# A change to a kernel

A Trainium2 kernel in Tile. Each change is traced through the code before it is run; then its result is given, and at the end why.

## The inputs

From the reference program:

~~~python
D_MODEL = 1024
BATCH = 1
SEQ = 1024
DEPTH = 1
GRID_W = 64
N_Q_HEADS = 16
N_KV_HEADS = 4
HEAD_DIM = 64
ROPE_THETA = 10000.0
Q_BLOCK = 128
SSD_EXPAND = 2
D_INNER = SSD_EXPAND * D_MODEL
SSD_HEAD_DIM = 64
N_SSD_HEADS = D_INNER // SSD_HEAD_DIM
N_SSD_GROUPS = 4
D_STATE = 128
D_CONV = 5
CHUNK = 128
D_FF = 4 * D_MODEL
EPS = 1e-6
ATTN_Q_DIM = N_Q_HEADS * HEAD_DIM
ATTN_KV_DIM = N_KV_HEADS * HEAD_DIM
CONV_DIM = D_INNER + 2 * N_SSD_GROUPS * D_STATE
D_IN_PROJ = ATTN_Q_DIM + 2 * ATTN_KV_DIM + CONV_DIM + D_INNER + 2 * N_SSD_HEADS + 2 * D_MODEL
kernel_name = "hybrid_gqa_ssd_griffin_merge_block"
_drawn_inputs = setup_inputs
def setup_inputs(seed: int = 0) -> dict:
    key = jax.random.key(seed)
    ks = jax.random.split(key, 20)
    f32 = jnp.float32
    L = DEPTH
    nrm = lambda k, shape, s: jax.random.normal(k, shape, f32) * s
    x = jax.random.normal(ks[0], (BATCH, SEQ, D_MODEL), f32)
    c = jax.random.normal(ks[1], (BATCH, D_MODEL), f32)
    w_ada = nrm(ks[2], (L, D_MODEL, 6 * D_MODEL), 0.5 * D_MODEL ** -0.5)
    b_ada = nrm(ks[3], (L, 6 * D_MODEL), 0.02)
    norm1_w = 1.0 + nrm(ks[4], (L, D_MODEL), 0.02)
    norm2_w = 1.0 + nrm(ks[5], (L, D_MODEL), 0.02)
    w_in = nrm(ks[6], (L, D_MODEL, D_IN_PROJ), D_MODEL ** -0.5)
    q_norm_w = 1.0 + nrm(ks[7], (L, HEAD_DIM), 0.02)
    k_norm_w = 1.0 + nrm(ks[8], (L, HEAD_DIM), 0.02)
    conv_w = nrm(ks[9], (L, D_CONV, CONV_DIM), D_CONV ** -0.5)
    conv_b = nrm(ks[10], (L, CONV_DIM), 0.02)
    A_log = jnp.log(jax.random.uniform(ks[11], (L, 2, N_SSD_HEADS), f32, 1.0, 16.0))
    dt0 = jnp.exp(jax.random.uniform(ks[12], (L, 2, N_SSD_HEADS), f32, np.log(1e-3), np.log(1e-1)))
    dt_bias = dt0 + jnp.log(-jnp.expm1(-dt0))
    ssd_D = 1.0 + nrm(ks[13], (L, N_SSD_HEADS), 0.02)
    ssd_norm_w = 1.0 + nrm(ks[14], (L, D_INNER), 0.02)
    w_attn_out = nrm(ks[15], (L, ATTN_Q_DIM, D_MODEL), ATTN_Q_DIM ** -0.5)
    w_ssd_out = nrm(ks[16], (L, D_INNER, D_MODEL), D_INNER ** -0.5)
    w_o = nrm(ks[17], (L, D_MODEL, D_MODEL), D_MODEL ** -0.5)
    w_mlp1 = nrm(ks[18], (L, D_MODEL, D_FF), D_MODEL ** -0.5)
    w_mlp2 = nrm(ks[19], (L, D_FF, D_MODEL), D_FF ** -0.5)
    return {"x": x, "c": c, "w_ada": w_ada, "b_ada": b_ada, "norm1_w": norm1_w, "norm2_w": norm2_w,
            "w_in": w_in, "q_norm_w": q_norm_w, "k_norm_w": k_norm_w, "conv_w": conv_w, "conv_b": conv_b,
            "A_log": A_log, "dt_bias": dt_bias, "ssd_D": ssd_D, "ssd_norm_w": ssd_norm_w,
            "w_attn_out": w_attn_out, "w_ssd_out": w_ssd_out, "w_o": w_o,
            "w_mlp1": w_mlp1, "w_mlp2": w_mlp2}
def setup_inputs(seed=0):
    import zlib
    import numpy as np
    out = dict(_drawn_inputs(seed))
    spreads = {}
    factors = {'norm1_w': 8.0,
     'norm2_w': 6.209,
     'q_norm_w': 8.0,
     'k_norm_w': 8.0,
     'conv_b': 27.682,
     'ssd_D': 64.0,
     'ssd_norm_w': 30.634}
    for name, (base, spread) in spreads.items():
        noise = np.random.default_rng([zlib.crc32(name.encode()), seed]).standard_normal(out[name].shape)
        drawn = base * np.exp(spread * noise) if base else spread * noise
        out[name] = __import__('jax').numpy.asarray(drawn.astype(out[name].dtype))
    for name, factor in factors.items():
        out[name] = (out[name] * factor).astype(out[name].dtype)
    return out
~~~

## The kernel

This version passes the check below. Parts that the changes do not touch are left out, as marked.

~~~python
from contextlib import ExitStack
import numpy as np
import concourse.bass as bass
import concourse.tile as tile
from concourse import mybir
from concourse._compat import with_exitstack
F32 = mybir.dt.float32
F32R = mybir.dt.float32r
BF16 = mybir.dt.bfloat16
AF = mybir.ActivationFunctionType
ALU = mybir.AluOpType
AX = mybir.AxisListType
PSUM = bass.MemoryType.PSUM
DRAM = bass.MemoryType.DRAM
P = 128
S = 1024
D = 1024
NT = S // P
KT = D // P
NH = 16
NKV = 4
HD = 64
DI = 2048
NSH = 32
NG = 4
DFF = 4096
EPS = 1e-6
OFF_K, OFF_V, OFF_X, OFF_B, OFF_C = 1024, 1280, 1536, 3584, 4096
OFF_Z, OFF_DT, OFF_G = 4608, 6656, 6720
QKV_N = 400
LEAD2 = 0
ZEARLY = 2
DT0, DTS = 12, 5
MSTEP = 2
L2 = 2
L0 = 18
HELD = 2
LOG = (1, 3)
NPRE = 5
GPOS = (2, 5, 8, 11, 16)
KR = 4
RING = 16
LA = 2
LA0 = 2
CE = ("GG", "GG", "GG", "GG")
CACC = 3
PADS = 4
YC = 1.7
PSX = 4
# ... lines 50 to 56 stand in the diff
def weave(tc, *streams, lead=0):
    st = [[g, float(total), 0.0, i] for i, (g, total) in enumerate(streams)]
    while st:
        for s in sorted(st, key=lambda e: e[2] / e[1]):
            try:
                if s[3] == 0 and lead:
                    with tc.high_priority(offset=lead):
                        cost = next(s[0])
                else:
                    cost = next(s[0])
            except StopIteration:
                st.remove(s)
                break
            if cost is not None:
                s[2] += cost
                break
        else:
            raise RuntimeError("no stream can go on")
def drain(g):
    for _ in g:
        pass
@with_exitstack
def block(ctx: ExitStack, tc: tile.TileContext, ia, out, upto=99, dbg=None):
    nc = tc.nc
    V, A, G, T = nc.vector, nc.scalar, nc.gpsimd, nc.tensor
    dma = nc.sync.dma_start
    adma = nc.scalar.dma_start
    x_in = ia["x"][0]
    w_ada, w_in = ia["w_ada"][0], ia["w_in"][0]
    w_ao, w_so, w_o = ia["w_attn_out"][0], ia["w_ssd_out"][0], ia["w_o"][0]
    w1, w2 = ia["w_mlp1"][0], ia["w_mlp2"][0]
    b_ada = ia["b_ada"][0]
    dp = ctx.enter_context(tc.tile_pool(name="dram", bufs=1, space=DRAM))
    def dram(name, shape):
        return dp.tile(shape, F32, name=name, tag=name)
    q1_d = [dram(f"q1_{h}", [P, S]) for h in range(NH)]
    k1_d = [dram(f"k1_{g}", [P, S]) for g in range(NKV)]
    k2_d = [dram(f"k2_{g}", [P, S]) for g in range(NKV)]
    v1_d = [dram(f"v1_{g}", [P, NT, P]) for g in range(NKV)]
    av_d = [dram(f"av_{t}", [P, S]) for t in range(NH // 2)]
    rz_d = dram("rz", [NH, S])
    xb_d = [dram(f"xb_{g}", [P, NT, 640]) for g in range(NG)]
    bc_d = [dram(f"bc_{g}", [P, 2, S]) for g in range(NG)]
    z_d = [dram(f"z_{g}", [P, NT, 512]) for g in range(NG)]
    gt_d = [dram(f"gt_{t}", [P, S]) for t in range(16)]
    a_d = [dram(f"a_{t}", [P, S]) for t in range(8)]
    s_d = [dram(f"s_{t}", [P, S]) for t in range(8)]
    pb_d = [[dram(f"pb_{g}_{c}", [P, 512]) for c in range(7)] for g in range(NG)]
    cr_d = [dram(f"cr_{d}", [4, 256, P]) for d in range(2)]
    cn_d = [dram(f"cn_{d}", [28, 64, P]) for d in range(2)]
    y_d = [dram(f"y_{g}", [P, 4, S]) for g in range(NG)]
    g_d = [dram(f"g_{i}", [D]) for i in range(2)]
    r_d = [[dram(f"r_{p}_{b}", [P, 512]) for b in range(7)] for p in range(DFF // P // 2)]
    h12_d = [[dram(f"h12_{q}_{j}", [P, 512]) for j in range(KT // 2)] for q in range(2)]
    x1_d = [dram(f"x1_{t}", [P, D]) for t in range(NT)]
    cp = ctx.enter_context(tc.tile_pool(name="const", bufs=1))
    masks = cp.tile([P, 5, P], F32, name="masks")
    dma(masks[:, 0], ia["masks"][:, 0])
    ident, GT, LT, LE, GE = (masks[:, i, :] for i in range(5))
    ones = cp.tile([P, P], F32, name="ones")
    V.memset(ones, 1.0)
    cwT = cp.tile([P, 120], F32, name="cwT")
    vecT = cp.tile([P, 104], F32, name="vecT")
    CB0, N1, N2, SN, BA = 0, 24, 32, 40, 56
    sc = cp.tile([P, 8], F32, name="sc")
    modc = cp.tile([P, 4, 8], F32, name="modc")
    s1 = cp.tile([P, 8], F32, name="s1")
    s2 = cp.tile([P, 8], F32, name="s2")
    scs = ExitStack()
    sp = scs.enter_context(tc.tile_pool(name="scan", bufs=1, side="right"))
    dt = sp.tile([P, NT, 64], F32, name="dt")
    dec = {k: sp.tile([P, NT, NSH], F32, name=k) for k in ("ef", "eb", "sf", "sb", "cf", "cb")}
    ssq = cp.tile([P, NT, NG], F32, name="ssq")
    def bc(ap, shape):
        return ap.to_broadcast(shape)
    def tt(e, o, a, b, op):
        e.tensor_tensor(out=o, in0=a, in1=b, op=op)
    def rstd(pool, y, ss, n, k, e=V):
        v = pool.tile([P, 64], F32, name="rs_v", tag="rs_v", bufs=2)[:, :k]
        t = pool.tile([P, 64], F32, name="rs_t", tag="rs_t", bufs=2)[:, :k]
        e.tensor_scalar(out=v, in0=ss, scalar1=1.0 / n, scalar2=EPS, op0=ALU.mult, op1=ALU.add)
        A.activation(y, v, AF.Abs_reciprocal_sqrt)
        tt(e, t, v, y, ALU.mult)
        tt(e, t, t, y, ALU.mult)
        e.tensor_scalar(out=t, in0=t, scalar1=-0.5, scalar2=1.5, op0=ALU.mult, op1=ALU.add)
        tt(e, y, y, t, ALU.mult)
    def split(hi, lo, src, e_hi=None, e_lo=None):
        (e_hi or A.copy)(hi, src)
        tt(e_lo or V, lo, src, hi.bitcast(F32), ALU.subtract)
    act = ctx.enter_context(tc.tile_pool(name="act", bufs=1))
# ... lines 147 to 172 stand in the diff
                for k in range(KT):
                    T.matmul(ps, hi[:, k], ahi[k][half], start=k == 0, stop=False)
# ... lines 175 to 180 stand in the diff
        for k in range(KT):
            wt = pool.tile([P, D], F32, name="wada", tag="wada", bufs=bufs)
            dma(wt, w_ada[k * P:(k + 1) * P, sl * D:(sl + 1) * D])
            if k == 0:
                V.tensor_scalar(out=acc, in0=wt, scalar1=sc[:, 0:1], scalar2=None, op0=ALU.mult)
            else:
                V.scalar_tensor_tensor(out=acc, in0=wt, scalar=sc[:, k:k + 1], in1=acc, op0=ALU.mult, op1=ALU.add)
            yield 1
        return acc
    def mod_col(acc, sl, mi, ps):
        for j in range(8):
            T.matmul(ps[:, j:j + 1], acc[:, j * P:(j + 1) * P], ones[:, 0:1], start=True, stop=True)
        tt(V, modc[:, mi], ps[:, 0:8], vecT[:, BA + sl * 8:BA + sl * 8 + 8], ALU.add)
    def scale_col(dst, mi, n0):
        V.scalar_tensor_tensor(out=dst, in0=modc[:, mi], scalar=1.0, in1=vecT[:, n0:n0 + 8], op0=ALU.add, op1=ALU.mult)
    hhi, hlo = act_tiles("h", KT)
    tws = ExitStack()
    twp = tws.enter_context(tc.tile_pool(name="tw", bufs=1, side="right", reuse_waits="tile"))
    def load_tw(n, srcs, e_lo=None):
        raw = twp.tile([P, 2, 512], F32, name="traw", tag="traw", bufs=2)
        c0 = 0
        for src in srcs:
            w = src.shape[1]
            dma(raw[:, :, c0:c0 + w], src.rearrange("(k p) c -> p k c", p=P))
            c0 += w
        hi = twp.tile([P, 2, 512], F32R, name="twh", tag="twh", bufs=5)
        lo = twp.tile([P, 2, 512], F32R, name="twl", tag="twl", bufs=5)
        split(hi[:, :, :n], lo[:, :, :n], raw[:, :, :n], e_lo=e_lo)
        return hi, lo
    def qkv_loads(g, e_lo=None):
        return [lambda kh=kh: load_tw(QKV_N, [w_in[kh * 256:(kh + 1) * 256, o:o + n] for o, n in (
            (256 * g, 256), (OFF_K + 64 * g, 64), (OFF_V + 64 * g, 64), (OFF_DT + 16 * g, 16))], e_lo) for kh in range(4)]
    psqs = ExitStack()
    psq = psqs.enter_context(tc.tile_pool(name="psq", bufs=1, space=PSUM, side="right", reuse_waits="tile"))
    with tc.tile_pool(name="p0", bufs=1) as p0, tc.tile_pool(name="ps0", bufs=1, space=PSUM) as ps0:
        rows = p0.tile([120, P], F32, name="rows1")
        rows2 = p0.tile([104, P], F32, name="rows2")
        crow = p0.tile([8, P], F32, name="crow")
        dma(crow, ia["c"][0].rearrange("(t p) -> t p", p=P))
        ps = ps0.tile([P, 512], F32, name="psv", tag="psv", bufs=2)
        T.transpose(ps[:, :8], crow, ident[:8, :8])
        A.activation(sc, ps[:, :8], AF.Silu)
        def load_rows():
            for r0, nm in ((BA, "b_ada"), (N1, "norm1_w"), (CB0, "conv_b"), (N2, "norm2_w"), (SN, "ssd_norm_w")):
                src = ia[nm][0].rearrange("(t p) -> t p", p=P)
                dma(rows2[r0:r0 + src.shape[0], :], src)
            ps = ps0.tile([P, 512], F32, name="psv", tag="psv", bufs=2)
            T.transpose(ps[:, :104], rows2, ident[:104, :104])
            V.tensor_copy(vecT, ps[:, :104])
        xs, xT = {}, {}
        ss = p0.tile([P, 8], F32, name="ss")
        rs = p0.tile([P, 8], F32, name="rs")
        def x_load(t):
            xs[t] = p0.tile([P, D], F32, name="xs", tag="xs", bufs=4)
            dma(xs[t], x_in[t * P:(t + 1) * P, :])
            junk = p0.tile([P, D], BF16, name="junk", tag="junk", bufs=1)
            A.activation(junk, xs[t], AF.Square, accum_out=ss[:, t:t + 1])
        def x_unit(half):
            h4 = slice(half * 4, half * 4 + 4)
            rstd(p0, rs[:, h4], ss[:, h4], D, 4, G)
            for t in range(half * 4, half * 4 + 4):
                if half and t % 2:
                    V.tensor_scalar(out=xs[t], in0=xs[t], scalar1=rs[:, t:t + 1], scalar2=None, op0=ALU.mult)
                else:
                    A.activation(xs[t], xs[t], AF.Copy, scale=rs[:, t:t + 1])
        def x_turn(half, k):
            ps = ps0.tile([P, 512], F32, name="pst", tag="pst", bufs=2)
            for t in range(4):
                T.transpose(ps[:, t * P:(t + 1) * P], xs[half * 4 + t][:, k * P:(k + 1) * P], ident)
            return ps
        def x_mod(half, turned):
            for k in range(KT):
                src = turned(k)
                hi, lo = hhi[k][half], hlo[k][half]
                A.activation(hi, src, AF.Identity, scale=s1[:, k:k + 1], bias=modc[:, 0, k:k + 1])
                if k % 2 == 0:
                    fb = p0.tile([P, D], F32, name="xf", tag="macc", bufs=2)
                f = fb[:, (k % 2) * 512:(k % 2 + 1) * 512]
                V.tensor_scalar(out=f, in0=src, scalar1=s1[:, k:k + 1], scalar2=modc[:, 0, k:k + 1], op0=ALU.mult, op1=ALU.add)
                late.append((G if k % 4 in LOG else V, lo, f, hi.bitcast(F32), ALU.subtract))
                while len(late) > 1:
                    tt(*late.pop(0))
            tt(*late.pop(0))
        late = []
# ... lines 265 to 278 left out
        with tc.manual_schedule(engines={mybir.EngineType.SP, mybir.EngineType.DVE}):
            def first_half(n):
                if n <= 4:
                    x_load(n - 1)
                if n == 4:
                    x_unit(0)
                    for k in range(KT):
# ... lines 286 to 307 left out
    if upto <= 0:
        return dict(hhi=hhi, hlo=hlo, s1=s1)
    def gemm_tm(psp, tag, bufs, n, loads, evac, nxt_loads, first=None):
        w = first or [f() for f in loads]
        nxt = []
        for t in range(NT):
# ... lines 314 to 316 left out
            ps = psp.tile([P, 512], F32, name=tag, tag=tag, bufs=bufs)
            o = ps[:, :n]
            for k in range(KT):
                hi, lo = w[k // 2]
                T.matmul(o, hhi[k][half][:, sl], hi[:, k % 2, :n], start=k == 0, stop=False)
                T.matmul(o, hhi[k][half][:, sl], lo[:, k % 2, :n], start=False, stop=False)
                T.matmul(o, hlo[k][half][:, sl], hi[:, k % 2, :n], start=False, stop=k == KT - 1)
                if k % 2:
                    yield 6 * n / 2400.0
            evac(t, o)
        return nxt
    def z_loads(g):
        return [lambda kh=kh: load_tw(512, [w_in[kh * 256:(kh + 1) * 256, OFF_Z + g * 512:OFF_Z + (g + 1) * 512]])
                for kh in range(4)]
    def z_evac(g):
        def evac(t, ps):
# ... lines 333 to 335 left out
        return evac
    def mod_stream(pool, psum, part):
        for sl, mi, gt in ((3, 2, None), (4, 3, None), (2, None, g_d[0]), (5, None, g_d[1]))[2 * part:2 * part + 2]:
            acc = yield from mod_acc(pool, sl, bufs=2, mb=1)
            if gt is None:
                mod_col(acc, sl, mi, psum())
            else:
                row = pool.tile([1, D], F32, name="grow", tag="wada", bufs=2)
                dma(row, b_ada[sl * D:(sl + 1) * D].unsqueeze(0))
                for hf in range(2):
                    ns = slice(hf * 512, (hf + 1) * 512)
# ... lines 347 to 353 left out
    with tc.tile_pool(name="p1", bufs=1, reuse_waits="tile") as p1, \
            tc.tile_pool(name="ps1", bufs=1, space=PSUM, reuse_waits="tile") as ps1:
        with tc.manual_schedule(engines={mybir.EngineType.SP}):
# ... lines 357 to 378 left out
        def qkv_post(g, half, raw):
            t0 = half * 4
            sq = p1.tile([P, 4, 5, HD], F32, name="sq", tag="sq", bufs=1)
            A.activation(sq, raw[:, :, 0:320].rearrange("p t (h d) -> p t h d", h=5), AF.Square)
# ... lines 383 to 387 left out
            tt(V, qn, raw[:, :, 0:320].rearrange("p t (h d) -> p t h d", h=5),
# ... lines 389 to 402 left out
            split(va[:, :, 0:HD], va[:, :, HD:P], raw[:, :, 320:384])
            V.tensor_copy(dtraw[:, t0:t0 + 4, 16 * g:16 * g + 16], raw[:, :, 384:400])
# ... lines 405 to 421 left out
        def run_todo(after):
            if todo and todo[0][0] <= after:
                todo.pop(0)[1]()
# ... lines 425 to 433 left out
        for g in range(NKV):
            raws = {}
            def evac(t, ps):
                half = t // 4
                if t % 4 == 0:
                    raws[half] = p1.tile([P, 4, QKV_N], F32, name="qkvr", tag="qkvr", bufs=2)
                A.copy(raws[half][:, t % 4], ps)
                if t % 4 == 3:
                    for j, f in enumerate(qkv_post(g, half, raws[half])):
                        todo.append((clock[0] + 21 + 2 * j, f))
            first = pump(gemm_tm(psq, "psq", 4, QKV_N, qkv_loads(g), evac,
                                 qkv_loads(g + 1) if g + 1 < NKV else z_loads(0), first))
        def dt_stream():
# ... lines 447 to 477 left out
            for nm, m, h0 in (("ef", LE, 0), ("sf", GT, 0), ("cf", ones, 0), ("eb", GE, 32), ("sb", LT, 32), ("cb", ones, 32)):
                if nm in ("ef", "eb"):
                    d = int(nm == "eb")
                    cs = p1.tile([P, 2, 2, 256], F32R, name="cs", tag="t1", bufs=1)
                    for b in range(2):
                        ps = ps1.tile([P, 512], F32, name="psd", tag="psd", bufs=2)
                        T.matmul(ps[:, :256], m, a2[:, b, :, h0:h0 + 32], start=True, stop=True)
                        src = ps[:, :256].rearrange("p (c g h) -> p h c g", c=NT, h=4)
                        hv, lv = (cs[:, b, q].rearrange("p (h c g) -> p h c g", h=4, c=NT) for q in range(2))
                        split(hv, lv, src)
# ... lines 488 to 534 left out
        while todo:
            todo.pop(0)[1]()
    if upto <= 1:
        return dict(dt=dt, dec=dec, q1_d=q1_d, k1_d=k1_d, k2_d=k2_d, v1_d=v1_d)
    wp = ctx.enter_context(tc.tile_pool(name="wp", bufs=2, reuse_waits="tile"))
    HK = KT // 2
# ... lines 541 to 546 left out
    def w1_op(src, e_hi=None, e_lo=None):
        hi, lo = op_slot()
        split(hi, lo, src, e_hi, e_lo)
# ... lines 550 to 561 left out
    with tc.tile_pool(name="p1m", bufs=1, reuse_waits="tile") as p1m, tc.tile_pool(name="ps1m", bufs=1, space=PSUM) as ps1m:
# ... lines 563 to 568 left out
        with tc.manual_schedule(engines={mybir.EngineType.PE}):
# ... lines 570 to 573 left out
    H11, H12, H21, H22 = ([(hhi[k + j][h], hlo[k + j][h]) for j in range(HK)] for k, h in ((0, 0), (0, 1), (HK, 0), (HK, 1)))
# ... lines 575 to 604 left out
    with tc.tile_pool(name="p2", bufs=1, reuse_waits="tile") as p2, \
# ... lines 606 to 608 left out
        def conv(i, pad):
            acc = accs.pop() if accs else acc_tile()
# ... lines 611 to 620 left out
            late.append(lambda: to_tokens(i, acc))
        late = []
        def to_tokens(i, y):
            st = p2.tile([P, NT, P], F32, name="cst", tag="cst", bufs=2)
            for hf in range(2):
                pt = ps2.tile([P, 512], F32, name="pst", tag="pst", bufs=2)
                for c in range(4):
                    T.transpose(pt[:, c * P:(c + 1) * P], y[:, (hf * 4 + c) * P:(hf * 4 + c + 1) * P], ident)
                A.copy(st[:, hf * 4:hf * 4 + 4], pt.rearrange("p (c n) -> p c n", c=4))
# ... lines 630 to 634 left out
        for j, pos in enumerate(GPOS):
            pairs.insert(pos, ("gate", GATES + 2 * j, OFF_G + (GATES + 2 * j) * P))
        LAST = len(pairs) - 1
        def load_pair(p):
            cs = slice(pairs[p][2], pairs[p][2] + 2 * P)
            rs = []
            for h in range(2):
                t = p2_tile("r1", [P, HK, 2, P], 1) if h and p else wp.tile([P, HK, 2, P], F32, name="r0", tag="wraw")
                dma(t, w_in[h * HK * P:(h + 1) * HK * P, cs].rearrange("(k p) (a c) -> p k a c", p=P, c=P))
# ... lines 644 to 650 left out
        def w_sum(a, b, op):
            t = p2_tile("ws", [P, HK, P], 4)
            tt(G, t, a, b, op)
            return t
        def product(w, b):
            ps = ps2.tile([P, 512], F32, name="psc", tag="psc", bufs=6)
            for j in range(HK):
                T.matmul(ps, w[0][:, j], b[j][0], start=j == 0, stop=False)
                T.matmul(ps, w[0][:, j], b[j][1], start=False, stop=False)
                T.matmul(ps, w[1][:, j], b[j][0], start=False, stop=j == HK - 1)
            return ps
        def pad_tile():
            t = p2.tile([P, S + 4], F32, name="pad", tag="pad", bufs=PADS)
            G.memset(t[:, 0:2], 0.0)
            G.memset(t[:, S + 2:S + 4], 0.0)
            return t
        H0, H1 = slice(2, 514), slice(514, 1026)
        nxt = load_pair(0)
        accs = []
        tus = [p2.tile([P, 2, 512], F32, name="u1", tag="cst", bufs=2)]
        pre = {"ws": [p2.tile([P, HK, P], F32, name="ws", tag="ws", bufs=4)],
               "c1": [p2.tile([P, 512], F32, name="c1", tag="c1", bufs=2)],
               "p5": [p2.tile([P, 512], F32, name="p5", tag="p5", bufs=1)],
               "r1": [p2.tile([P, HK, 2, P], F32, name="r1", tag="r1", bufs=1)]}
        def p2_tile(tag, shape, bufs):
            return pre[tag].pop() if pre[tag] else p2.tile(shape, F32, name=tag, tag=tag, bufs=bufs)
        def first_sum():
            for j in range(HK):
                tu = tus.pop() if tus else p2.tile([P, 2, 512], F32, name="u1", tag="cst", bufs=2)
                t, u = tu[:, 0], tu[:, 1]
                tt(V, t, H12[j][0].bitcast(F32), H11[j][0].bitcast(F32), ALU.subtract)
                tt(V, u, H12[j][1].bitcast(F32), H11[j][1].bitcast(F32), ALU.subtract)
                tt(V, t, t, u, ALU.add)
                split(*H12[j], t)
        for p, (kind, i0, _) in enumerate(pairs):
            r0, r1 = nxt
            a11, a21, a12, a22 = r0[:, :, 0], r0[:, :, 1], r1[:, :, 0], r1[:, :, 1]
            pa, pb = pad_tile(), pad_tile()
            def fifth():
                t = p2_tile("p5", [P, 512], 1)
                A.copy(t, product(w1_op(sm1, e_lo=G), H12))
                return t
            sm1 = w_sum(a21, a22, ALU.add)
            if p == LAST:
                p5 = fifth()
                for j in range(HK):
                    for q in range(2):
                        dma(H12[j][q].bitcast(F32), h12_d[q][j])
            c1 = p2_tile("c1", [P, 512], 2)
            A.copy(c1, product(w1_op(a11), H11))
            sm2 = w_sum(sm1, a11, ALU.subtract)
            tt(V, pa[:, H0], c1, product(w1_op(a12), H21), ALU.add)
            tt(V, pa[:, H1], c1, product(w1_op(sm2, e_lo=G), U2), ALU.add)
            if p == 0:
                first_sum()
            sm3 = w_sum(a11, a21, ALU.subtract)
            tt(V, pb[:, H1], pa[:, H1], product(w1_op(sm3, e_lo=G), U3), ALU.add)
            if late:
                late.pop(0)()
            tt(V, pb[:, H0], pb[:, H1], product(w1_op(a22), U4), ALU.subtract)
            if p < LAST:
                nxt = load_pair(p + 1)
                p5 = fifth()
            tt(G, pb[:, H1], pb[:, H1], p5, ALU.add)
            tt(G, pa[:, H1], pa[:, H1], p5, ALU.add)
            if late:
                late.pop(0)()
            sm4 = w_sum(a12, sm2, ALU.subtract)
            done(kind, i0 + 1, pb)
            tt(V, pa[:, H1], pa[:, H1], product(w1_op(sm4, e_lo=G), H22), ALU.add)
            done(kind, i0, pa)
        while late:
            late.pop(0)()
    sts.close()
    if upto <= 2:
        return dict( z_d=z_d, s2=s2, modc=modc)
    with tc.tile_pool(name="p3k", bufs=1, reuse_waits="tile") as p3k, \
            tc.tile_pool(name="p3", bufs=1, reuse_waits="tile") as p3, \
            tc.tile_pool(name="ps3", bufs=1, space=PSUM, reuse_waits="tile") as ps3:
        def gates_stream(pool, psp, i0, i1, bufs=2, e_lo=None):
            def evac(i, half, ps):
# ... lines 732 to 745 stand in the diff
                raws = [p3.tile([P, 512], F32, name="araw", tag="araw", bufs=2) for half in range(2)]
                for half in range(2):
                    dma(raws[half], av_d[k][:, half * 512:(half + 1) * 512])
                u0 = units[0]
                while units[0] < min(u0 + 3, NH * NT + 3):
                    yield None
                for half in range(2):
                    split(hi[k][half], lo[k][half], raws[half], e_lo=G)
                yield 2
            w_ahead["a"] = hi, lo
        def beside():
            yield from gates_stream(p3, ps3, 0, GATES, 1, G)
            yield from load_a()
        def attn_stream():
            kv, qs = {}, {}
            def load_head(h):
                g = h // 4
                if h % 4 == 0:
                    k1, k2, v1 = (p3k.tile(shp, F32R, name=nm, tag=nm, bufs=2)
                                  for nm, shp in (("k1", [P, S]), ("k2", [P, S]), ("v1", [P, NT, P])))
                    dma(k1.bitcast(F32), k1_d[g])
                    kv[g] = k1, k2, v1
                qs[h] = p3k.tile([P, S], F32R, name="q1", tag="q1", bufs=2)
                dma(qs[h].bitcast(F32), q1_d[h])
                if h % 4 == 0:
                    dma(k2.bitcast(F32), k2_d[g])
                    dma(v1.bitcast(F32), v1_d[g])
            zall = p3.tile([P, NH * NT], F32, name="zall")
            sms, pfs, phs, pls = {}, {}, {}, {}
            def scores(u):
                h, t = divmod(u, NT)
                q1 = qs[h]
                k1, k2, _ = kv[h // 4]
                ps = ps3.tile([P, S], F32, name="pss", tag="pss", bufs=2)
                ts = slice(t * P, (t + 1) * P)
                for n in range(2):
                    T.matmul(ps[:, n * 512:(n + 1) * 512], q1[:, ts], k1[:, n * 512:(n + 1) * 512], start=True, stop=False)
                for n in range(2):
                    T.matmul(ps[:, n * 512:(n + 1) * 512], q1[:, ts], k2[:, n * 512:(n + 1) * 512], start=False, stop=True)
                nm = p3.tile([P, 1], F32, name="nm", tag="nm", bufs=4)
                V.tensor_reduce(out=nm, in_=ps, axis=AX.X, op=ALU.max, negate=True)
                sms[u] = ps, nm
            def weights(u):
                ps, nm = sms.pop(u)
                pfs[u] = p3.tile([P, S], F32, name="pf", tag="pf", bufs=2)
                A.activation(pfs[u], ps, AF.Exp, bias=nm, accum_out=zall[:, u:u + 1])
            def turn(u, hf):
                pf = pfs[u]
                b, j = divmod(u, 4)
                if j == 0:
                    phs[b, hf] = p3.tile([P, 4, 512], F32R, name="ph", tag="ph", bufs=3)
                    pls[b, hf] = p3.tile([P, 4, 512], F32R, name="pl", tag="pl", bufs=3)
                pt = ps3.tile([P, 4, P], F32, name="pst", tag="pst", bufs=2)
                for k in range(4):
                    T.transpose(pt[:, k], pf[:, (hf * 4 + k) * P:(hf * 4 + k + 1) * P], ident)
                js = slice(j * P, (j + 1) * P)
                split(phs[b, hf][:, :, js], pls[b, hf][:, :, js], pt)
            pvs, rzs, zis = {}, {}, {}
            def sums(b):
                pz = ps3.tile([P, 4, P], F32, name="pst", tag="pst", bufs=2)
                T.transpose(pz[0:4, 0], zis.pop(b), ident)
                zr = p3.tile([4, P], F32, name="zr", tag="zr", bufs=1)
                A.copy(zr, pz[0:4, 0])
                row = rz_d[b // 2, (b % 2) * 512:(b % 2 + 1) * 512]
                adma(row.rearrange("(t p) -> t p", p=P), zr)
                rzs[b] = p3.tile([HD, 512], F32, name="rz", tag="rz", bufs=2)
                dma(rzs[b], row.partition_broadcast(HD))
            def values(b, hf):
                h = b // 2
                v1 = kv[h // 4][2]
                if hf == 0:
                    pvs[b] = ps3.tile([P, 512], F32, name="pv", tag="pv", bufs=1)
                pv, ph, pl = pvs[b], phs.pop((b, hf)), pls.pop((b, hf))
                for k in range(4):
                    kt = hf * 4 + k
                    if kt == 0:
                        T.matmul(pv, v1[:, 0], ph[:, 0], start=True, stop=False)
                    T.matmul(pv[:HD], v1[:, kt, 0:HD], pl[:, k], start=False, stop=False)
                    if kt:
                        T.matmul(pv, v1[:, kt], ph[:, k], start=False, stop=kt == NT - 1)
                    if k == 1:
                        yield 0.92
                if hf == 1:
                    ax = p3.tile([HD, 512], F32, name="ax", tag="ax", bufs=1)
                    A.copy(ax, pv[HD:])
                    av = p3.tile([HD, 512], F32, name="av", tag="av", bufs=2)
                    tt(V, av, ax, pv[:HD], ALU.add)
                    tt(G, av, av, rzs.pop(b), ALU.mult)
                    dma(av_d[h // 2][(h % 2) * HD:(h % 2 + 1) * HD, (b % 2) * 512:(b % 2 + 1) * 512], av)
                    heads[0] = (b + 1) // 2
                yield 0.92
            def all_values(b):
                for hf in range(2):
                    yield from values(b, hf)
            NU = NH * NT
            load_head(0)
            load_head(1)
            yield L0
            for u in range(2):
                scores(u)
                yield 0.92
            weights(0)
            pvq = iter(())
            for u in range(NU + 4):
                units[0] = u
                if u % NT == 4 and 1 < u // NT + 1 < NH:
                    load_head(u // NT + 1)
                b = u // 4 - 1
                if u % 4 == 0 and u:
                    zis[b] = p3.tile([P, 4], F32, name="zi", tag="zi", bufs=2)
                    V.reciprocal(zis[b], zall[:, 4 * b:4 * b + 4])
                for hf in range(2):
                    if u < NU:
                        turn(u, hf)
                        yield 0.44
                    if hf == 0:
                        c = next(pvq, None)
                        if c:
                            yield c
                if u + 2 < NU:
                    scores(u + 2)
                    yield 0.92
                if b in zis:
                    sums(b)
                if u + 1 < NU:
                    weights(u + 1)
                if u % 4 == 3 and u < NU:
                    pvq = all_values(u // 4)
        with tc.manual_schedule(engines=M2):
            weave(tc, (attn_stream(), 128 * 2.72 + L0), (beside(), GATES * 10.4 + 18), lead=LEAD2)
    if upto <= 3:
        return dict(gt_d=gt_d, av_d=av_d, rz_d=rz_d)
    def out_stream(ps_pool, tag, wsrcs, hi, lo, dst, pool, then=None, bufs=2, ws=None):
        def evac(i, half, ps):
            st = pool.tile([P, 512], F32, name="ost", tag="ost", bufs=2)
            A.copy(st, ps)
            adma(dst[i][:, half * 512:(half + 1) * 512], st)
        yield from gemm_cm(ps_pool, tag, wsrcs, hi, lo, evac, bufs=bufs, pair=True, then=then, ws=ws)
    def load_g(pool, k0, hi, lo):
        for half in range(2):
            for k in range(KT):
                t = k0 + k
                w = vecT[:, SN + t:SN + t + 1]
                r = pool.tile([P, 512], F32, name="graw", tag="araw", bufs=3)
                dma(r, y_d[t // 4][:, t % 4, half * 512:(half + 1) * 512])
                A.activation(hi[k][half], r, AF.Copy, scale=w)
                V.scalar_tensor_tensor(out=lo[k][half], in0=r, scalar=w, in1=hi[k][half].bitcast(F32), op0=ALU.mult, op1=ALU.subtract)
    with tc.tile_pool(name="p4", bufs=1, reuse_waits="tile") as p4, \
            tc.tile_pool(name="ps4", bufs=1, space=PSUM, reuse_waits="tile") as ps4:
        cst = [[p4.tile([P, 2, P], F32R, name=f"cst{i}{d}") for d in range(2)] for i in range(2)]
        cmv = [[p4.tile([P, 4, 2, P], F32R, name=f"cmv{i}{d}") for d in range(2)] for i in range(2)]
        pick = wp.tile([P, KT, P], F32, name="pick", tag="wraw")[0:28].rearrange("p (h a) l -> p h a l", h=4)
        dma(pick[0:20], ia["pick"])
        for q in range(2):
            dma(pick[20 + 4 * q:24 + 4 * q], ia["pick"][0:4])
        identr = p4.tile([P, P], F32R, name="identr")
        V.tensor_copy(identr, ident)
        bars = [p4.tile([P, 4, P], F32R, name=f"bar{d}") for d in range(2)]
        for d, m in enumerate((LE, GE)):
            V.tensor_scalar(out=bars[d], in0=bc(m.unsqueeze(1), [P, 4, P]), scalar1=-1.0, scalar2=BAR, op0=ALU.add, op1=ALU.mult)
        for i in range(2):
            for d in range(2):
                G.memset(cst[i][d].bitcast(F32), 0.0)
                G.memset(cmv[i][d].bitcast(F32), 0.0)
                V.tensor_copy(cmv[i][d][0:28], pick)
        Dbc = p4.tile([P, NSH], F32, name="Dbc")
        dma(Dbc, ia["ssd_D"][0].partition_broadcast(P))
        cnt = [0]
        def bwd_stream(g):
            hs = slice(8 * g, 8 * g + 8)
            prev = None
            for c in range(7, 0, -1):
                xb = p4.tile([P, 640], F32, name="xbb", tag="xbb", bufs=2)
                dma(xb, xb_d[g][:, c])
# ... lines 920 to 977 left out
        def scan_off(e, prev, ed):
# ... lines 979 to 982 left out
            if prev is None:
# ... lines 984 to 989 left out
        def scan_state(e, prevf):
# ... lines 991 to 997 left out
            if prevf is None:
# ... lines 999 to 1020 left out
        ahi, alo = w_ahead.pop("a")
        ghi, glo = act_tiles("g", KT)
# ... lines 1023 to 1058 left out
        def products():
            yield from out_stream(ps4, "psg", [w_cols(w_ao, i * P) for i in range(KT)], ahi, alo, a_d, p4, ws=w_ahead)
            while pipe["done"] < 16:
                yield None
            yield from out_stream(ps4, "psg", [w_cols(w_so, i * P) for i in range(KT - HELD)], ghi, glo, s_d, p4,
# ... lines 1064 to 1071 left out
    def half_tiles(pool, tag, name):
        t = [[[pool.tile([P, 512], F32R, name=f"{name}{p}_{k}_{h}", tag=tag, bufs=32) for p in ("h", "l")]
              for k in range(KT)] for h in range(2)]
        return [[[t[h][k][p] for h in range(2)] for k in range(KT)] for p in range(2)]
    def mrg_tiles(name):
        return [[[mp.tile([P, 512], F32R, name=f"{name}{p}_{k}_{h}", tag="mrg", bufs=32)
                  for h in range(2)] for k in range(KT)] for p in ("h", "l")]
    wos = ExitStack()
    wop = wos.enter_context(tc.tile_pool(name="wop", bufs=1, reuse_waits="tile"))
    wo_raw = []
    def load_wo():
        raw = wop.tile([P, D], F32, name="woraw", tag="woraw", bufs=4)
        k = len(wo_raw)
        dma(raw, w_o[k * P:(k + 1) * P, :])
        wo_raw.append(raw)
    g2hi, g2lo = mrg_tiles("g2")
    with tc.tile_pool(name="p5", bufs=1, reuse_waits="tile") as p5, \
# ... lines 1089 to 1091 left out
        order = list(range(KT - HELD, KT)) + list(range(KT - HELD))
# ... lines 1093 to 1096 left out
        def norm_rows():
            for hf in range(2):
                ps = ps5.tile([P, 512], F32, name="psr", tag="psr", bufs=2)
                for c in range(4):
                    dg = p5.tile([P, P], F32, name="dg", tag="dg", bufs=2)
                    V.tensor_scalar(out=dg, in0=ident, scalar1=rs8[:, hf * 4 + c:hf * 4 + c + 1], scalar2=None, op0=ALU.mult)
                    T.matmul(ps[:, c * P:(c + 1) * P], ones, dg, start=True, stop=True)
                A.copy(rbc[:, hf * 512:(hf + 1) * 512], ps)
        def merge(i, half, ps):
            hs = slice(half * 512, (half + 1) * 512)
            ld = []
            for nm, src in (("e_a", a_d[i]), ("e_ga", gt_d[i]), ("e_gs", gt_d[8 + i]), ("e_s", s_d[i])):
# ... lines 1109 to 1111 left out
                dma(t, src[:, hs])
# ... lines 1113 to 1125 left out
        nxt = load_w(w_cols(w_so, jobs[0][0] * P, jobs[0][1] * KT))
        for n, (i, second) in enumerate(jobs):
            hi, lo = nxt
            if n + 1 < len(jobs):
                nxt = load_w(w_cols(w_so, jobs[n + 1][0] * P, jobs[n + 1][1] * KT))
            if n == 1:
                load_g(p5, KT, g2hi, g2lo)
# ... lines 1133 to 1136 left out
            ahi, alo = (g2hi, g2lo) if second else (ghi, glo)
            if not second:
                part[i] = [ps5.tile([P, 512], F32, name="psg", tag="psg", bufs=6) for _ in range(2)]
            for half in range(2):
                ps = part[i][half] if i in part else ps5.tile([P, 512], F32, name="psg", tag="psg", bufs=6)
                for k in range(KT):
                    T.matmul(ps, hi[:, k], ahi[k][half], start=k == 0 and (i not in part or not second), stop=False)
                    T.matmul(ps, hi[:, k], alo[k][half], start=False, stop=False)
                    T.matmul(ps, lo[:, k], ahi[k][half], start=False, stop=bool(second) and k == KT - 1)
# ... lines 1146 to 1162 left out
    def early_ops(p):
        raw = wp.tile([P, KT, P], F32, name="wraw", tag="wraw")
        dma(raw, w_cols(w1, 2 * p * P))
        return w1_op(raw[:, 0:HK]), w1_op(raw[:, HK:KT])
# ... lines 1167 to 1171 left out
    with tc.tile_pool(name="p6", bufs=1, reuse_waits="tile") as p6:
        gate1 = p6.tile([P, D], F32, name="gate1")
        dma(gate1, g_d[0].partition_broadcast(P))
        for k in range(KT):
# ... lines 1176 to 1180 left out
        def turned(hf, k):
            ps = ps7.tile([P, 512], F32, name="pst", tag="ps1", bufs=4)
            for j in range(4):
                T.transpose(ps[:, j * P:(j + 1) * P], x1[hf * 4 + j][:, k * P:(k + 1) * P], ident)
# ... lines 1185 to 1187 left out
        for t in range(NT):
# ... lines 1189 to 1191 left out
            for n in range(2):
# ... lines 1193 to 1196 left out
                for k in range(KT):
                    T.matmul(ps, mhi[k][th][:, sl], whi[k][n], start=k == 0, stop=False)
                    T.matmul(ps, mhi[k][th][:, sl], wlo[k][n], start=False, stop=False)
                    T.matmul(ps, mlo[k][th][:, sl], whi[k][n], start=False, stop=k == KT - 1)
# ... lines 1201 to 1208 left out
            if t == 4:
                for k in range(KT):
# ... lines 1211 to 1227 left out
        for j in range(HK):
# ... lines 1229 to 1235 left out
            split(*T2[j], t2, e_lo=G)
            tt(V, t3, fb, fa, ALU.subtract)
            split(*T3[j], t3, e_lo=G)
            tt(V, t4, t2, f0[HK + j], ALU.subtract)
            split(*T4[j], t4, e_hi=V.tensor_copy, e_lo=G)
# ... lines 1241 to 1244 left out
    with tc.tile_pool(name="p7", bufs=1, reuse_waits="tile") as p7:
        A11, A12, A22, S1, S2, S3, S4 = range(7)
        def keep(p, b, c):
            V.scalar_tensor_tensor(out=c, in0=c, scalar=0.0, in1=c, op0=ALU.max, op1=ALU.mult)
            if b is not None:
# ... lines 1250 to 1273 left out
        def load_raw(p):
# ... lines 1275 to 1278 left out
            dma(r1, w1[HK * P:KT * P, cs].rearrange("(k p) (a c) -> p k a c", p=P, c=P))
            return r0, r1
        def w_sum(a, b, op):
            t = p7.tile([P, HK, P], F32, name="ws", tag="ws", bufs=4)
# ... lines 1283 to 1286 left out
        src = {B11_: (0, 0), B12_: (0, 1), B21_: (1, 0), B22_: (1, 1)}
        slots, aring = {}, []
        def blk(b, k):
            return slots[b][k]
        def load(rd, b, k):
            if rd < NR:
                q, h = src[b]
# ... lines 1294 to 1306 left out
        def operand(x, e_lo):
            t = next(op_ring)()
            split(t[:, 0], t[:, 1], x, e_lo=e_lo)
# ... lines 1310 to 1348 left out
        raws = {0: load_raw(0)}
        for p in range(NP):
            if p + 1 < NP:
                raws[p + 1] = load_raw(p + 1)
            r0, r1 = raws.pop(p)
            a11, a21, a12, a22 = r0[:, :, 0], r0[:, :, 1], r1[:, :, 0], r1[:, :, 1]
            if p < NPRE:
                c1, b11 = c1s.pop(p), tmp("b11")
# ... lines 1357 to 1396 left out
        slots[b] = [act_tile("sl") for k in range(KR)]
# ... lines 1398 to 1400 left out
    with tc.tile_pool(name="p8", bufs=1, reuse_waits="tile") as p8:
# ... lines 1402 to 1439 left out
        for rd in range(NR):
            last = rd == NR - 1
            for i, p in enumerate(ORDER):
                pss = [ps7.tile([P, 512], F32, name="p2", tag=("ps1", "ps2")[i % 2 if rd % 2 == 0 else 1 - i % 2], bufs=4) for t in range(4)]
                for k in range(KR):
# ... lines 1445 to 1447 left out
                    a, b = ready.pop(n)
# ... lines 1449 to 1464 left out
_INS = ["x", "c", "w_ada", "b_ada", "norm1_w", "norm2_w", "w_in", "q_norm_w", "k_norm_w", "conv_w", "conv_b",
# ... lines 1466 to 1483 left out
def kernel(**inputs):
    import concourse.bacc as bacc
    from concourse.bass_utils import run_bass_kernel_spmd
    nc = bacc.Bacc("TRN2", target_bir_lowering=False, num_devices=1)
    arrays, ia = {}, {}
    for name, a in {**{n: np.ascontiguousarray(inputs[n]) for n in _INS}, **constants()}.items():
        arrays[f"in_{name}_dram"] = a
        ia[name] = nc.dram_tensor(f"in_{name}_dram", a.shape, mybir.dt.from_np(a.dtype), kind="ExternalInput").ap()
# ... lines 1492 to 1496 left out
~~~

## The check

Each version is built for the chip and then run in the instruction-level simulator with its race detector on. The run must end, and the outputs must be finite and agree with the reference within bounds. A version can fail by a data race, a semaphore race, a deadlock, NaN or inf, wrong values, a read of memory that it has not written, or a refusal by the build. The simulator fills memory that was never written with NaN and refuses most reads of bytes that still belong to an earlier tile. Tile gives a tile its slot at its first write; tiles of one tag take their slots in the order in which the code first writes them, while other ready work may be reordered; a deadlock over slots is found when the kernel is built. The race detector takes semaphore waits and drains, with what follows from them, as order. Queue order serves between TensorE's matmuls and transposes, except in the row-tile case below; on another engine it does not order a compute instruction's write after an earlier compute instruction's read, whatever the distance. It also counts as data races, when nothing orders them, two engines on one PSUM bank and 32-partition quadrant, reads included; two matmuls from different row tiles of one tiling mode into one bank and quadrant; and two Pool instructions in which different Q7 cores both read or both write the same 16 partitions, the cores being counted from each operand's start partition. A wait on an engine's compute instruction covers its earlier compute instructions. Most reads of SBUF or PSUM bytes last written under another tensor's name are refused, padding included.

## Change 1, to the kernel above

~~~diff
--- before.py
+++ after.py
@@ -50,7 +50,7 @@
 SC0, SC1 = 26, 3.5
 GATES = 16 - 2 * len(GPOS)
 M3 = {mybir.EngineType.PE}
-M2 = {mybir.EngineType.PE}
+M2 = {mybir.EngineType.PE, mybir.EngineType.Activation, mybir.EngineType.DVE}
 LEAD3 = 400
 BIG = 1.5 * 2.0 ** 15
 BAR = 1e30
@@ -147,26 +147,32 @@
     def act_tiles(name, n):
         return [[[act.tile([P, 512], F32R, name=f"{name}{p}_{k}_{h}", tag="act", bufs=32)
                   for h in range(2)] for k in range(n)] for p in ("h", "l")]
-    def load_w(src, shape=(KT, P), e_lo=None):
+    def raw_w(src, shape=(KT, P)):
         raw = wp.tile([P, *shape], F32, name="wraw", tag="wraw")
         dma(raw, src)
+        return raw
+    def load_w(src, shape=(KT, P), e_lo=None, raw=None):
+        raw = raw_w(src, shape) if raw is None else raw
         hi = wp.tile([P, *shape], F32R, name="whi", tag="whi")
         lo = wp.tile([P, *shape], F32R, name="wlo", tag="wlo")
         split(hi, lo, raw, e_lo=e_lo)
         return hi, lo
     def w_cols(w, c0, k0=0):
         return w[k0 * P:(k0 + KT) * P, c0:c0 + P].rearrange("(k p) c -> p k c", p=P)
-    def gemm_cm(ps_pool, tag, wsrcs, ahi, alo, evac, bufs=None, pair=False, then=None, e_lo=None, ws=None):
+    def gemm_cm(ps_pool, tag, wsrcs, ahi, alo, evac, bufs=None, pair=False, then=None, e_lo=None, ws=None, late=None):
         ws = ws or {0: load_w(wsrcs[0], e_lo=e_lo)}
         if then:
             then()
-        n = len(wsrcs)
+        n, raws = len(wsrcs), {}
         order = [(i, h) for i in range(n) for h in range(2)]
         if pair:
             order[:4] = [(0, 0), (1, 0), (0, 1), (1, 1)]
         for i, half in order:
             if half == 0 and i + 1 < n and i + 1 not in ws:
-                ws[i + 1] = load_w(wsrcs[i + 1], e_lo=e_lo)
+                if late is None:
+                    ws[i + 1] = load_w(wsrcs[i + 1], e_lo=e_lo)
+                else:
+                    raws[i + 1] = raw_w(wsrcs[i + 1])
             hi, lo = ws[i]
             if 1:
                 ps = ps_pool.tile([P, 512], F32, name=tag, tag=tag, bufs=bufs)
@@ -175,6 +181,8 @@
                     T.matmul(ps, hi[:, k], alo[k][half], start=False, stop=False)
                     T.matmul(ps, lo[:, k], ahi[k][half], start=False, stop=k == KT - 1)
                     yield 0.65
+                    if k == late and i + 1 in raws:
+                        ws[i + 1] = load_w(None, e_lo=e_lo, raw=raws.pop(i + 1))
                 evac(i, half, ps)
     def mod_acc(pool, sl, bufs=3, mb=2):
         acc = pool.tile([P, D], F32, name="macc", tag="macc", bufs=mb)
@@ -732,14 +740,15 @@
                 st = pool.tile([P, 512], F32, name="ost", tag="ost", bufs=2)
                 A.copy(st, ps)
                 adma(gt_d[i0 + i][:, half * 512:(half + 1) * 512], st)
-            yield from gemm_cm(psp, "psg", [w_cols(w_in, OFF_G + i * P) for i in range(i0, i1)], hhi, hlo, evac, bufs=bufs, e_lo=e_lo)
+            yield from gemm_cm(psp, "psg", [w_cols(w_in, OFF_G + i * P) for i in range(i0, i1)], hhi, hlo, evac, bufs=bufs, e_lo=e_lo, late=5)
         heads, units = [0], [0]
         w_ahead = {}
         def load_a():
             hi, lo = act_tiles("a", KT)
+            raws = [raw_w(w_cols(w_ao, i * P)) for i in range(2)]
             for i in range(2):
-                w_ahead[i] = load_w(w_cols(w_ao, i * P), e_lo=G)
-            yield 2
+                yield 2
+                w_ahead[i] = load_w(None, e_lo=G, raw=raws[i])
             for k in range(KT):
                 while heads[0] < 2 * k + 2:
                     yield None
~~~

### Trace

1. The diff, hunk by hunk.
- `M2` gains Activation and DVE: the attention `manual_schedule` now fixes code order on three engines, not PE alone.
- `raw_w` is split out of `load_w` (tag `wraw`, pool `wp`, `bufs=2`). `load_w` takes a ready `raw`; tags `whi`, `wlo`.
- `gemm_cm` gains `late`: at `half == 0` only the DMA of weight i+1 is issued.
- After step `k == late` the split of weight i+1 is issued.
- `gates_stream` passes `late=5`. `GATES` = 16 − 2·5 = 6; tag `psg` has `bufs=1`.
- `load_a` loads both `w_ao` raws first, then yields before each split.

2. Other callers. `out_stream` leaves `late=None`, so `raws` stays empty and `k == late` is never true. Its instructions are unchanged.

3. Shapes and space. `load_w(None, ..., raw=...)` keeps the default `(KT, P)`, so `hi`, `lo` and `raw` are all [128, 8, 128]. `src=None` is not touched when `raw` is given. No tag or `bufs` grows. The split is still `A.copy` for hi and GpSimd for lo, both on SBUF operands.

4. The gates loop by hand (n = 6, `pair=False`).
- Start: `ws[0]` is loaded and split.
- (0,0): `raws[1]` is loaded; after k=5, `ws[1]` is split and `raws` is empty.
- (0,1): no load, and `1 in raws` is false.
- (3,0): `raws[4]` is loaded and split at k=5; `ws[3]` was made during (2,0).
- (5,0): `i + 1 < n` fails; `ws[5]` was made during (4,0).
Every `hi, lo = ws[i]` finds its key, written before its first matmul.

5. Slots of `wraw`, `whi`, `wlo` in the gates, two each. Raw i+1 takes the slot of raw i−1, whose readers (the split in (i−2,0), or the start) are earlier in code. `whi` i+1 takes the slot of `whi` i−1, last read by the matmuls of (i−1,1), which precede (i,0). With ACT in code order, `A.copy(hi, raw)` waits only on work written before it, such as PE work and a DMA.

6. `load_a` weights. Both raws are live together and fill the two `wraw` slots; the earlier holders, gate raws 4 and 5, were split in (3,0) and (4,0). `w_ahead[0]` takes the `whi` slot of gate weight 4 and `w_ahead[1]` that of gate weight 5, both fully read before `load_a` starts. Each is split once from `raws[i]`. The keys 0, 1 and "a" are the same as before, and the later `pick` tile finds both raws released.

7. Does fixed order on ACT or DVE make an instruction wait for a later one on its own queue? This needs a slot whose releasing reader comes later in code than the next write. Tag by tag in `attn_stream`:
- `pss` (2): `scores(u + 2)` reuses the slot of u. Its last reader, `weights(u)`, was issued in trip u−1, or before the loop for u=0.
- `nm` (4), `pf` (2): `weights(u + 1)` reuses `pf` u−1, read by `turn(u−1, ·)` one trip earlier.
- `pst` (2): each `pt` is read by the `split` that follows it at once; `pz` is read by `A.copy(zr, ...)`.
- `zi` (2): written at u%4==0 and read by `sums(b)` in the same trip.
- `zr` (1): read by the `adma` that directly follows it.

8. `ph`/`pl` with 3 slots, the tightest count. Allocation order is (0,0), (0,1), (1,0), (1,1), and so on. `pvq = all_values(0)` is set at u=3, and `next` runs once per trip after `turn(u, 0)`.
- u=4: `turn(4,0)` writes (1,0) into the third slot. `next` then issues k=0,1 of `values(0,0)` and yields. `turn(4,1)` now writes (1,1), the fourth tile, which needs the slot of (0,0).
- The readers k=2,3 of (0,0) are issued only at u=5's `next`, after `turn(5,0)`.
So the write `split(phs[b, hf][:, :, js], pls[b, hf][:, :, js], pt)` for (1,1) is earlier in code than the release of its slot. Under PE-only order this must also have been resolvable, so the PE chain is checked next.

9. PE order around u=4, 5: T(4,0), values k0,1, T(4,1), scores(6), the `sums(0)` transpose, any gate matmuls woven in, T(5,0), values k2,3.
- `pst` allocations run A = pt(4,0), B = pt(4,1), C = `pz`, D = pt(5,0).
- C takes A's slot, freed by split(4,0). D takes the next slot released.
- If D had to take B's slot, it would wait for split(4,1), which waits for values k2,3, which sit behind T(5,0) on PE. The passing code would then hang.
- The count resolves because Tile hands out slots from a free pool. C is released once `A.copy(zr, pz[0:4, 0])` runs, so D takes C's slot while B is still held.
- That required ACT to run `A.copy(zr, ...)` ahead of the blocked hi copy of split(4,1). ACT was free to be reordered before the change.

10. The same point with the new `M2`. ACT order is now: copy hi(4,0), copy hi(4,1), `A.copy(zr, ...)`, `weights(5)`.
- Copy hi(4,1) is the first write of `ph` (1,1). All three slots are held: (0,0), (0,1), (1,0).
- (0,0) is released after values k2,3; (0,1) and (1,0) are released later still.
- Values k2,3 follow T(5,0) on PE, an order already fixed by the old `M2`.
- T(5,0) reads `pfs[5]`, written by `A.activation(pfs[u], ps, AF.Exp, ...)` in `weights(5)`.
- `weights(5)` is behind copy hi(4,1) on ACT.
The cycle is: copy hi(4,1) → slot of (0,0) → values k2,3 → T(5,0) → `weights(5)` → copy hi(4,1). The Trainium skill, page "PSUM — Partial Sum Buffer", states that the ScalarE and VectorE queues are strict FIFO and that matmuls start in program order, so no engine can step around it.

11. Could the generator run further at u=4? `values(0,0)` stops at `if k == 1: yield 0.92`, and `next(pvq, None)` is called only under `if hf == 0`. k=2,3 therefore cannot be issued before `turn(4,1)`. The weave inserts only `beside()` work and changes none of this order. A second cycle exists on DVE: the lo subtract of (1,1) needs a `pl` slot and holds `pt` B, while C cannot be freed by ACT, which leaves T(5,0) without a `pst` slot. The same pattern recurs at u=8, 12, and on.

12. Remaining places. `pv` (1), `ax` (1), `av` (2) and `rz` (2) are released in code order: block b finishes at u=4b+7, before block b+1 opens. `araw` in `load_a` is unchanged. The body of `manual_schedule` is not printed; its name and the diff's reordering of splits both fit code order on the listed engines.

13. Weighing. The weight changes of steps 2 to 6 close cleanly, with no unwritten read and no new space. The fault is step 10: a slot cycle through `ph` at u=4 that holds on every schedule once ACT keeps code order alongside PE. It concerns slots, so it should surface when the kernel is built, before any value is computed. The forecast is a deadlock.

Verdict before the run: it deadlocks (chance of passing: 12 in 100).

### Result

The version deadlocked.

~~~text
DeadlockException: Deadlock detected!
Tile q1_7067 (needed by I-7068, InstDMACopy from kernel.py::778) is waiting for a slot of tag 'q1' (without tag= or offset=, a tile's tag is its name) of pool 'p3k' (bufs=2); all of that tag's slots are held by q1_6619, q1_6623.
Tile k1_8789 (needed by I-8792, InstDMACopy from kernel.py::775) is waiting for a slot of tag 'k1' (without tag= or offset=, a tile's tag is its name) of pool 'p3k' (bufs=2); all of that tag's slots are held by k1_6615, k1_7636.
Tile k2_8790 (needed by I-8795, InstDMACopy from kernel.py::780) is waiting for a slot of tag 'k2' (without tag= or offset=, a tile's tag is its name) of pool 'p3k' (bufs=2); all of that tag's slots are held by k2_6616, k2_7637.
Tile v1_8791 (needed by I-8796, InstDMACopy from kernel.py::781) is waiting for a slot of tag 'v1' (without tag= or offset=, a tile's tag is its name) of pool 'p3k' (bufs=2); all of that tag's slots are held by v1_6617, v1_7638.
Tile wraw_8304 (needed by I-8305, InstDMACopy from kernel.py::152) is waiting for a slot of tag 'wraw' (without tag= or offset=, a tile's tag is its name) of pool 'wp' (bufs=2); all of that tag's slots are held by wraw_7045, wraw_7679.
Tile ph_6800 (needed by I-6807, InstTensorCopy from kernel.py::144) is waiting for a slot of tag 'ph' (without tag= or offset=, a tile's tag is its name) of pool 'p3' (bufs=3); all of that tag's slots are held by ph_6675, ph_6684, ph_6786.
If the tiles on a line above must be live at the same time, raise bufs= for their tag or give some of them another tag.
  line 1502, in kernel: with tile.TileContext(nc, schedule_with_timeline_sim=True) as tc:
~~~

## Trying a fix

Steps 8 and 10 found this fault. `ph_6800` is the tile of (1,1). Its three slots are held by `ph_6675`, `ph_6684` and `ph_6786`, the tiles of (0,0), (0,1) and (1,0). A repair must issue the last readers of (0,0) before `turn(4, 1)`.

~~~diff
--- before.py
+++ after.py
@@ -869,7 +869,8 @@
                         yield 0.44
                     if hf == 0:
-                        c = next(pvq, None)
-                        if c:
-                            yield c
+                        for _ in range(1 if u % 4 else 2):
+                            c = next(pvq, None)
+                            if c:
+                                yield c
                 if u + 2 < NU:
                     scores(u + 2)
~~~

At each u divisible by 4, all of `values(b, 0)` now precedes `turn(u, 1)`, so the fourth `ph` and `pl` tiles find a released slot. `values(b, 1)` ends at u=4b+6, after `sums(b)` at u=4b+4, and before block b+2 opens. No tile grows. Every other printed tag of both streams closes in code order. What remains is any left-out use of `M2`, or a second fault hidden by the build's stop. Chance of passing: 80 in 100.

The patched version passed the check.

The pass confirms that both halves of `values(b, 0)` can stand before `turn(4b+4, 1)`, with the larger `M2` and the `late` splits kept; the patched version was not run on a chip. The patch cures the fault for the check. It gives up the value matmuls between the transposes of u=4b+7. The "must" in the text before the patch is too strong: the message also offers a larger `bufs`, whose space no run tested. The message gives no block numbers; that the holders are (0,0), (0,1) and (1,0) follows from the order in which the code makes the tiles.

## Why change 1 failed

The rule comes from the code and the message: with PE and ACT both in code order, a first write on ACT may not need a slot whose last reader depends on later ACT work. Before the change `M2` held PE alone, so ACT could run `weights(5)` and `A.copy(zr, ...)` ahead of the blocked copy. The waits on the other tags likely follow from the stall.

On a chip. The build stops while the instructions are being ordered, so no program exists and nothing reaches a chip.

The trace in hindsight. Step 10 decided it, on the slot count of step 8. The in-order queues that it cites were there before the change too; what closes the cycle is that `M2` now also fixes the order in which ACT's instructions are put on its queue.

Step 11 is false in "A second cycle exists on DVE". The transposes of `turn(5, 0)` and the k=2,3 matmuls wait on no DVE instruction behind the blocked subtract. The `pst` edge runs through `A.copy(zr, ...)` on ACT, behind the blocked hi copy. The message lists no `pl` or `pst` wait.

Step 9 (free-pool slot reuse) and step 12 (what `manual_schedule` does) rested on unprinted builder behaviour. The result supports step 12's reading, and the patched version keeps the weight changes of steps 2 to 6.

To carry over. When an engine is added to a `manual_schedule` set, list for each tag that engine writes or reads the allocations that exceed `bufs`. Check that the release of the slot each one needs does not depend, through any engine, on work that an engine in code order holds behind an instruction waiting for that slot. Run the generator yields by hand, since they place those readers in code order.
